# Layer with three-branch attention, spatial gating, memory cross-attention and gated feed-forward

A Trainium2 kernel in raw Bass, and a series of changes to it. Each change is traced through the code, then its result is given.

Weights arrive as numbered chunks in four `WRAW` slots; the scalar engine copies each into a high part `WH`, the GPSIMD engine subtracts to get the low part `WL`, and `panel` accumulates three matmuls per unit into one of two `LB` banks. A loop of `PAIRS` = 4 turns handles two heads per turn: scores go to the `SB` banks, the vector engine reduces them into `MN` and `PP`, the scalar engine exponentiates, transposes pass through `RB`, and the weighted values gather in `OB`. After the loop come the gated merge, cross-attention over the memory with `MH` = 4 heads, and the feed-forward part, their weight panels fed by operands split into high and low parts. Each engine runs its own instruction stream, and counting semaphores such as `s_done`, `s_free`, `r_free`, `o_done` and `o_free` order writers and readers. Many dependent steps within the vector engine are ordered by `dve_step`, whose running count `Steps` keeps and `chain` awaits.

## The inputs

The reference program's inputs, by name, type and shape:

~~~text
x: float32 [1, 512, 1024]
mem: float32 [1, 256, 1024]
norm_mix: float32 [1, 1024]
w_in: float32 [1, 1024, 2328]
w_cmp_k1: float32 [1, 2048, 128]
w_cmp_k2: float32 [1, 128, 64]
w_cmp_v1: float32 [1, 2048, 128]
w_cmp_v2: float32 [1, 128, 64]
pe_cmp_k: float32 [1, 32, 64]
pe_cmp_v: float32 [1, 32, 64]
ln_sgu: float32 [1, 512]
w_spatial: float32 [1, 4, 128, 128]
b_spatial: float32 [1, 4, 128]
w_proj_a: float32 [1, 512, 1024]
w_proj_b: float32 [1, 512, 1024]
w_merge: float32 [1, 1024, 2048]
b_merge: float32 [1, 2048]
w_out: float32 [1, 1024, 1024]
norm_mem_q: float32 [1, 1024]
norm_mem_kv: float32 [1, 1024]
w_mq: float32 [1, 1024, 512]
w_mkv: float32 [1, 1024, 1024]
w_mo: float32 [1, 512, 1024]
norm_ffn: float32 [1, 1024]
w_gate_up: float32 [1, 1024, 5632]
w_down: float32 [1, 2816, 1024]
norm_final: float32 [1024]
~~~

## The kernel

This version passes the check below. Parts that the changes do not touch are left out, as marked.

~~~python
from contextlib import ExitStack
import numpy as np
P = 128
T = 512
D = 1024
KT = D // P
TB = T // P
HD = 64
PAIRS = 4
NCMP = 31
CJ = 16
MEM = 256
MB = MEM // P
MH = 4
FT = 2816 // P
SLOTS = 4
CW = KT * P
C_MEM, N_MEM = 0, 8
C_IN = C_MEM + N_MEM
N_IN = 7
C_ATT = C_IN + N_IN
N_ATT = 4 * PAIRS
C_MRG = C_ATT + N_ATT
N_MRG = 20
C_OUT = C_MRG + N_MRG
C_MQ = C_OUT + KT
C_MO = C_MQ + MH
C_GU = C_MO + KT // 2
C_DN = C_GU + 2 * FT
NCHUNK = C_DN + 3 * KT
P_ATT = C_ATT
P_MRG = C_MRG
P_OUT = P_MRG + 28
P_MQ = P_OUT + KT
P_MO = P_MQ + MH
P_GU = P_MO + KT
P_DN = P_GU + 2 * FT
C_AB = [C_MRG + 4 + n for n in range(4)] + [C_MRG + 16 + n for n in range(4)]
P_AB = [P_MRG + 4 + 2 * n for n in range(4)] + [P_MRG + 20 + 2 * n for n in range(4)]
FREE_MQ = P_OUT
FREE_GU = FREE_MQ + MH
F_MEMRMS, F_XRMS, F_HID, F_CMP = 0, 1, 2, 3
F_ATT, F_PAIR = 4, 18
F_SGU = F_ATT + F_PAIR * PAIRS
F_QRMS = F_SGU + 4
F_CROSS = F_QRMS + 1
F_FRMS = F_CROSS + 2 * MH
F_ORMS = F_FRMS + 1
R_MEM, R_SLC, R_WIN, R_GATE = 0, 4, 5, 6
R_ATT, R_PAIR = 7, 16
R_CROSS = R_ATT + R_PAIR * PAIRS
KS, KW, VS, VW, KC_, VC_ = 0, 512, 1024, 1280, 1536, 1568
KVW = 1632
_cols = [("gmix", KT), ("gmem", KT), ("gq", KT), ("gf", KT), ("gfin", KT), ("bm", 2 * KT), ("lng", 4),
         ("slope", 8), ("valid", TB), ("eps", 1), ("eps4", 1), ("w2k", P), ("w2v", HD), ("pe", 64),
         ("ident", P), ("tri", P), ("tab", 640), ("ws", 4 * P)]
COL, NCOL = {}, 0
# ... lines 58 to 61 left out
MASKED = 1e32
SC_MEM = float(P) ** -0.5
GC, GA = 0.7978845608028654, 0.044715
def unit_off(qb):
    return P * qb * (qb + 1) // 2
def row_off(kb):
    return sum((TB - k) * P for k in range(kb))
class Steps:
    def __init__(self):
        self.base, self.k, self.turn = 0, 0, None
    def add(self):
        self.k += 1
        return 1
    def now(self):
        return self.base + self.k if self.turn is None else self.base + self.k + self.turn * self.per
    def enter(self, turn, per):
        self.base, self.k, self.turn, self.per = self.base + self.k, 0, turn, per
    def leave(self, turns):
        assert self.k == self.per, (self.k, self.per)
        self.base, self.k, self.turn = self.base + self.per * turns, 0, None
def build(nc, wpk, xT, memT, w1d, cst, bsp, out):
# ... lines 83 to 85 left out
    ALU, ACT, AX = mybir.AluOpType, mybir.ActivationFunctionType, mybir.AxisListType.X
    with ExitStack() as ctx:
        total = 52800
        arena = ctx.enter_context(nc.sbuf_tensor("arena", [P, total], F32))
        base = arena_base(nc, arena, total)
        def at(name, off, shape, dt=F32):
            n = int(np.prod(shape[1:]))
            assert off + n <= total, (name, off + n)
            return nc.alloc_sbuf_tensor_at(name, shape, dt, offset=base + 4 * off)
        def sem(name):
            return ctx.enter_context(nc.semaphore(name))
        o = 0
        WRAW = at("w_raw", o, [P, SLOTS, KT, P])
        WL = at("w_lo", o, [P, SLOTS, KT, P], F32R)
        o += SLOTS * CW
        WH = at("w_hi", o, [P, SLOTS, KT, P], F32R)
        o += SLOTS * CW
        XH = at("x_hi", o, [P, KT, T], F32R)
        OUTT = at("out_t", o, [P, KT, T])
        o += KT * T
        XL = at("x_lo", o, [P, KT, T], F32R)
        o += KT * T
        CST = at("cst", o, [P, NCOL])
        o += NCOL
        ONES = at("ones", o, [P, P]); o += P
        RS = at("rs", o, [P, T]); o += T
        RSM = at("rs_mem", o, [P, MEM]); o += MEM
        ACC = at("acc", o, [P, T]); o += T
        SQ = at("sq", o, [P, 2, T]); o += 2 * T
        Z = at("z", o, [P, 4, T]); o += 4 * T
        BH = at("bh", o, [P, 2 * KT]); o += 2 * KT
        BB = at("bb", o, [P, 4, P]); o += 4 * P
        GT = at("gt", o, [P, TB, 24]); o += TB * 24
        MN = at("mn", o, [P, 16]); o += 16
        DEN = at("den", o, [P, 16]); o += 16
        RD = at("rd", o, [P, 16]); o += 16
        MC = at("mc", o, [P, 2, TB]); o += 8
        DC = at("dc", o, [P, 2, TB]); o += 8
        RC = at("rc", o, [P, 2, TB]); o += 8
        HOLD = at("hold", o, [P, 16]); o += 16
        BN = at("bn", o, [P, TB, 6]); o += TB * 6
        BA = at("ba", o, [P, TB, 2]); o += TB * 2
        LS = at("ls", o, [P, TB]); o += 8
        z0 = o
        H = at("h", z0, [P, KT, T])
        U = at("u", z0, [P, 4, T])
        VT = at("v_tok", z0 + 2048, [P, TB, T])
        MK = at("mk", z0 + 4096, [P, MH, MEM])
        MV = at("mv", z0 + 5120, [P, MB, MH * P])
        z = z0 + 6144
        ONH = at("on_hi", z, [P, PAIRS, T], F32R)
        ONL = at("on_lo", z + 2048, [P, PAIRS, T], F32R)
        W1 = at("w1", z, [P, 2, CJ, P])
        OXH = at("ox_hi", z, [P, MH, T], F32R)
        OXL = at("ox_lo", z + 2048, [P, MH, T], F32R)
        SIG = at("sig", z + 4096, [P, 8, T])
        KC = at("kc", z + 4096, [P, 2, T])
        G = at("g", z + 5120, [P, 2, CJ, 2 * NCMP])
        HZ = at("hz", z + 7168, [P, 2, 4 * NCMP])
        P2 = at("p2", z + 4096, [P, 2, TB, MEM])
        PT2 = at("pt2", z + 6144, [P, 2, MB, T])
        KV = at("kv", z + 8192, [P, 2, KVW])
        KVS = at("kvs", z + 11456, [P, KVW])
        Q = at("q", z + 13088, [P, T])
        PP = at("pp", z + 13600, [P, 2, 1280])
        PT = at("pt", z + 16160, [P, 2, 1280])
        PC = at("pc", z + 18720, [P, 2, TB, 32])
        PCT = at("pct", z + 18976, [NCMP, 2, T])
        DN = at("dn", z + 20000, [P, 2, 640])
        MRAW = at("mem_raw", z + 8192, [P, KT, MEM])
        MSQ = at("mem_sq", z + 10240, [P, KT, MEM])
        MHH = at("mem_hi", z + 13600, [P, KT, MEM], F32R)
        MHL = at("mem_lo", z + 15648, [P, KT, MEM], F32R)
        OSH = at("os_hi", z + 8192, [P, 4, T], F32R)
        OSL = at("os_lo", z + 10240, [P, 4, T], F32R)
        MXH = at("mix_hi", z + 12288, [P, KT, T], F32R)
        MXL = at("mix_lo", z + 16384, [P, KT, T], F32R)
        HQ = at("hq", z + 20480, [P, 2, T])
        HH = at("hid_hi", z, [P, FT, T], F32R)
        HL = at("hid_lo", z + FT * T, [P, FT, T], F32R)
        def cc(name, a=0, b=None):
            c, w = COL[name]
            return CST[:, c + a:c + (w if b is None else b)]
        IDENT = cc("ident")
        LB = [ctx.enter_context(nc.psum_tensor(f"lin{i}", [P, T], F32)) for i in range(2)]
        SB = [ctx.enter_context(nc.psum_tensor(f"score{i}", [P, T], F32)) for i in range(3)]
        RB = [ctx.enter_context(nc.psum_tensor(f"turn{i}", [P, T], F32)) for i in range(2)]
        OB = ctx.enter_context(nc.psum_tensor("heads", [P, T], F32))
# ... lines 174 to 187 left out
        panel_free = sem("panel_free")
        s_done, s_free = sem("s_done"), sem("s_free")
        r_done, r_free = sem("r_done"), sem("r_free")
        o_done, o_free = sem("o_done"), sem("o_free")
        gelu_sq, gelu_arg, gelu_tanh, gelu_done = sem("gelu_sq"), sem("gelu_arg"), sem("gelu_tanh"), sem("gelu_done")
        g_ready = sem("g_ready")
        kv_staged, dn_staged = sem("kv_staged"), sem("dn_staged")
        cmp_arg, cmp_exp, cmp_ready = sem("cmp_arg"), sem("cmp_exp"), sem("cmp_ready")
        p_max, p_exp, p_ready = sem("p_max"), sem("p_exp"), sem("p_ready")
        sig_ready = sem("sig_ready")
        onhi_ready, onlo_ready = sem("onhi_ready"), sem("onlo_ready")
# ... lines 199 to 202 left out
        hid_ready, hidhi_ready, hidlo_ready = sem("hid_ready"), sem("hidhi_ready"), sem("hidlo_ready")
        dve_step = sem("dve_step")
        gates_ready = sem("gates_ready")
        out_ready, out_stored = sem("out_ready"), sem("out_stored")
        block = ctx.enter_context(nc.Block())
        def chunk_slot(i):
            return i % SLOTS
        @block.sync
        def _(sp):
            def load(i, s):
                sp.dma_start(WRAW[:, s, :, :], wpk[i].rearrange("p (u c) -> p u c", u=KT)).then_inc(w_loaded[s], 16)
# ... lines 214 to 228 left out
        def _(pool):
            pool.memset(ONES[:, :], 1.0 / D).then_inc(ones_ready, 1)
            def split(i, s):
                pool.wait_ge(hi_ready, i + 1)
                pool.tensor_tensor(WL[:, s, :, :], WRAW[:, s, :, :], WH[:, s, :, :].bitcast(F32),
                                   ALU.subtract).then_inc(lo_ready, 1)
            with pool.Fori(0, NCHUNK // SLOTS) as g:
                for s in range(SLOTS):
                    split(g * SLOTS + s, s)
            for i in range(NCHUNK // SLOTS * SLOTS, NCHUNK):
                split(i, i % SLOTS)
        @block.scalar
        def _(act):
# ... lines 242 to 247 left out
            def w_hi(i, s=None, turn=None):
                s = i % SLOTS if s is None else s
                act.wait_ge(w_loaded[s], 16 * (i // SLOTS + 1) if turn is None else turn)
                act.activation(WH[:, s, :, :], WRAW[:, s, :, :], ACT.Copy).then_inc(hi_ready, 1)
            def root(n, width, eps_bank, dst):
                act.wait_ge(s_done, n + 1)
                act.activation(dst, eps_bank[:, 0:width], ACT.Sqrt, bias=cc("eps")).then_inc(rms_ready, 1)
            def x_tile(n, gain, count):
                act.activation(XH[:, n, :], H[:, n, :], ACT.Copy, scale=gain).then_inc(xhi_ready, 1)
                if count >= 2:
                    act.wait_ge(acc_ready, count - 1)
                act.activation(SQ[:, count % 2, :], H[:, n, :], ACT.Square).then_inc(sq_ready, 1)
# ... lines 260 to 262 left out
            for k in range(KT):
                act.activation(MHH[:, k, :], MRAW[:, k, :], ACT.Copy, scale=cc("gmem", k, k + 1)).then_inc(memhi_ready, 1)
            w_hi(1)
            act.activation(MSQ[:, :, :], MRAW[:, :, :], ACT.Square).then_inc(memsq_ready, 1)
            w_hi(2)
            root(F_MEMRMS, MEM, SB[F_MEMRMS % 3], RSM[:, :])
            for i in range(N_MEM):
                w_hi(i + 3)
                act.wait_ge(x_loaded[i // 4], 16)
                x_tile(i, cc("gmix", i, i + 1), i)
                if i > 4:
                    n = i - 5
# ... lines 275 to 284 left out
            w_hi(14)
            act.wait_ge(s_free, F_HID + 1)
            act.activation(HZ[:, 1, :], HZ[:, 0, :], ACT.Square).then_inc(gelu_sq, 1)
            act.wait_ge(gelu_arg, 1)
            act.activation(HZ[:, 1, :], HZ[:, 1, :], ACT.Tanh, scale=GC).then_inc(gelu_tanh, 1)
            def turned_values(n, off):
                act.wait_ge(r_done, n + 1)
                for g in range(2):
                    ins = act.activation(KV[:, g, off:off + TB * HD].rearrange("p (b d) -> p b d", b=TB),
                                         RB[n % 2][:, :].rearrange("p (b g d) -> p g b d", b=TB, g=2)[:, g, :, :],
                                         ACT.Copy)
                ins.then_inc(r_free, 1)
# ... lines 297 to 299 left out
            w_hi(16)
            act.wait_ge(r_done, R_GATE + 1)
            act.activation(GT[:, :, :], RB[R_GATE % 2][:, 0:TB * 24].rearrange("p (b c) -> p b c", b=TB),
                           ACT.Tanh, scale=0.5).then_inc(r_free, 1)
            w_hi(17)
            with act.Fori(0, PAIRS) as c:
                pan, fil, tur = P_ATT + c * 4, F_ATT + c * F_PAIR, R_ATT + c * R_PAIR
                def ahead(k):
                    i = C_ATT + k + 3
                    w_hi(i, i % SLOTS, (i // SLOTS + 1) * 16 + c * 16)
                def exps(u):
                    for qb in range(TB):
                        act.wait_ge(s_free, fil + (2 + 4 * u + qb + 1))
                        w = (qb + 1) * P
                        sl = PP[:, u % 2, unit_off(qb):unit_off(qb) + w]
                        j = 4 * u + qb
                        ins = act.activation(sl, sl, ACT.Exp, bias=MN[:, j:j + 1], scale=-1.0,
                                             accum_out=DEN[:, j:j + 1])
                    ins.then_inc(p_exp, 1)
                def turned(u):
                    for f in range(3):
                        k = 2 + 3 * u + f + (2 if u >= 2 else 0)
                        act.wait_ge(r_done, tur + (k + 1))
                        bank = RB[(R_ATT + k) % 2]
                        pt = PT[:, u % 2, :]
                        if f == 0:
                            ins = act.activation(pt[:, 0:512], bank[:, 0:512], ACT.Copy)
                        elif f == 1:
                            act.activation(pt[:, row_off(1):row_off(1) + 384], bank[:, 0:384], ACT.Copy)
                            ins = act.activation(pt[:, row_off(3):row_off(3) + 128], bank[:, 384:512], ACT.Copy)
                        else:
                            ins = act.activation(pt[:, row_off(2):row_off(2) + 256], bank[:, 0:256], ACT.Copy)
                        ins.then_inc(r_free, 1)
                ahead(0)
                act.wait_ge(o_free, c + 1)
                act.wait_ge(gates_ready, 1)
                act.activation(KVS[:, :], KV[:, bass.ds(c // 2, 1), :].rearrange("p a n -> p (a n)"), ACT.Copy).then_inc(kv_staged, 1)
                for e in range(2):
                    sc, _ = COL["slope"]
                    ins = act.activation(DN[:, e, :], cc("tab"), ACT.Copy, scale=CST[:, bass.ds(c * 2 + (sc + e), 1)])
                ins.then_inc(dn_staged, 1)
                ahead(1)
                for e in range(2):
                    act.wait_ge(cmp_arg, c * 2 + (e + 1))
                    act.activation(PC[:, e, :, 0:NCMP], PC[:, e, :, 0:NCMP], ACT.Exp, scale=-1.0).then_inc(cmp_exp, 1)
                exps(0)
                act.wait_ge(panel_free, pan + 2)
# ... lines 347 to 370 left out
                sg = SIG[:, bass.ds(c, 1), :].rearrange("p a n -> p (a n)")
                act.activation(sg, sg, ACT.Tanh, scale=0.5, bias=BH[:, bass.ds(c, 1)]).then_inc(sig_ready, 1)
                turned(2)
                turned(3)
                act.wait_ge(o_done, c + 1)
                act.activation(ONH[:, bass.ds(c, 1), :].rearrange("p a n -> p (a n)"), OB[:, :], ACT.Copy).then_inc(onhi_ready, 1)
            act.wait_ge(ln_var, 1)
            act.activation(LS[:, :], BA[:, :, 1:2].rearrange("p b a -> p (b a)"), ACT.Sqrt, bias=cc("eps4")).then_inc(ln_std, 1)
            def gate_tile(sig, pan, chunk, col):
                act.wait_ge(panel_free, pan + 1)
                act.activation(SIG[:, sig, :], SIG[:, sig, :], ACT.Tanh, scale=0.5,
                               bias=BH[:, col:col + 1]).then_inc(sig_ready, 1)
                w_hi(chunk + 3)
            gate_tile(4, P_MRG, C_MRG, KT)
# ... lines 385 to 406 left out
                    act.wait_ge(h_ready, n + 1)
                    act.wait_ge(acc_ready, n + (KT - 1))
                    hn = H[:, bass.ds(n, 1), :].rearrange("p a n -> p (a n)")
                    act.activation(XH[:, bass.ds(n, 1), :].rearrange("p a n -> p (a n)"), hn, ACT.Copy,
                                   scale=CST[:, bass.ds(n + COL["gq"][0], 1)]).then_inc(xhi_ready, 1)
                    act.activation(SQ[:, k % 2, :], hn, ACT.Square).then_inc(sq_ready, 1)
                    i = C_OUT + 3 + k
                    w_hi(i, i % SLOTS, r * 16 + (i // SLOTS + 1) * 16)
            root(F_QRMS, T, SB[F_QRMS % 3], RS[:, :])
            def cross_exp(n):
                for qb in range(TB):
                    if qb % 2 == 0:
                        act.wait_ge(p_max, 2 * n + qb // 2 + 1)
                    j = 4 * (n % 2) + qb
                    bank = SB[(F_CROSS + 2 * n + qb // 2) % 3]
                    ins = act.activation(P2[:, n % 2, qb, :], bank[:, (qb % 2) * MEM:(qb % 2 + 1) * MEM], ACT.Exp,
                                         bias=MN[:, j:j + 1], scale=-1.0, accum_out=DEN[:, j:j + 1])
                    if qb % 2:
                        ins.then_inc(s_free, 1)
            def cross_turned(n):
                for b in range(MB):
                    k = R_CROSS + 2 * n + b
                    act.wait_ge(r_done, k + 1)
                    act.activation(PT2[:, n % 2, b, :], RB[k % 2][:, :], ACT.Copy).then_inc(r_free, 1)
            def cross_o(n):
                act.wait_ge(o_done, PAIRS + n + 1)
                act.activation(OXH[:, n, :], OB[:, :], ACT.Copy).then_inc(onhi_ready, 1)
            for n in range(MH):
                cross_exp(n)
                w_hi(C_MQ + n + 3)
# ... lines 437 to 441 left out
            for k in range(KT):
                n = k
                act.wait_ge(h_ready, KT + n + 1)
                act.activation(XH[:, n, :], H[:, n, :], ACT.Copy, scale=cc("gf", n, n + 1)).then_inc(xhi_ready, 1)
                act.wait_ge(acc_ready, 2 * KT + n - 1)
                act.activation(SQ[:, k % 2, :], H[:, n, :], ACT.Square).then_inc(sq_ready, 1)
# ... lines 448 to 470 left out
        def _(dve):
            st = Steps()
            def chain():
                dve.wait_ge(dve_step, st.now())
            def x_lo(n, gain, count):
                dve.wait_ge(xhi_ready, count + 1)
                dve.scalar_tensor_tensor(XL[:, n, :], H[:, n, :], gain, XH[:, n, :].bitcast(F32),
                                         ALU.mult, ALU.subtract).then_inc(xlo_ready, 1)
            def add_square(count, first, k2):
                dve.wait_ge(sq_ready, count + 1)
                if first:
                    dve.tensor_copy(ACC[:, :], SQ[:, k2, :]).then_inc(acc_ready, 1)
                else:
                    dve.wait_ge(acc_ready, count)
                    dve.tensor_tensor(ACC[:, :], ACC[:, :], SQ[:, k2, :], ALU.add).then_inc(acc_ready, 1)
            def inverse(n_root, dst):
                dve.wait_ge(rms_ready, n_root)
                dve.reciprocal(dst, dst).then_inc(s_free, 1)
            def times_rms(p, dst, w=T, rs=None, lo=0, hi=P, dlo=None):
                rs = RS if rs is None else rs
                return dve.tensor_tensor(dst, LB[p % 2][lo:hi, 0:w], rs[lo:hi, 0:w], ALU.mult)
            dve.wait_ge(cst_loaded, 16)
            for g in range(4):
                w = CST[:, COL["ws"][0] + g * P:COL["ws"][0] + (g + 1) * P]
                dve.tensor_tensor(w, w, cc("tri"), ALU.mult)
            dve.tensor_scalar(BH[:, :], cc("bm"), 0.5, None, ALU.mult).then_inc(o_free, 1)
            dve.wait_ge(mem_loaded, 16)
            for k in range(KT):
                dve.wait_ge(memhi_ready, k + 1)
                dve.scalar_tensor_tensor(MHL[:, k, :], MRAW[:, k, :], cc("gmem", k, k + 1), MHH[:, k, :].bitcast(F32),
                                         ALU.mult, ALU.subtract).then_inc(memlo_ready, 1)
            inverse(1, RSM[:, :])
            for i in range(N_MEM):
                dve.wait_ge(x_loaded[i // 4], 16)
                x_lo(i, cc("gmix", i, i + 1), i)
                add_square(i, i == 0, i % 2)
                dve.wait_ge(s_free, 1)
                dve.wait_ge(chunk_used, i + 1)
                if i < MH:
                    times_rms(i, MK[:, i, :], MEM, RSM).then_inc(panel_free, 1)
                else:
                    if i >= MH + 2:
                        dve.wait_ge(r_done, R_MEM + i - MH - 1)
                    times_rms(i, Z[:, i % 2, 0:MEM], MEM, RSM).then_inc(panel_free, 1)
            inverse(2, RS[:, :])
            dve.wait_ge(memlo_ready, KT)
            dve.memset(KV[:, :, KC_:KVW], 0.0).then_inc(dve_step, st.add())
            dve.wait_ge(s_free, F_XRMS + 1)
            for s in range(2):
                dve.wait_ge(chunk_used, C_IN + s + 1)
# ... lines 521 to 532 left out
            def keys_in(p, off):
                dve.wait_ge(chunk_used, p + 1)
                for g in range(2):
                    for half in range(2):
                        ins = dve.tensor_tensor(KV[half * HD:(half + 1) * HD, g, off:off + T],
                                                LB[p % 2][g * HD:(g + 1) * HD, :], RS[g * HD:(g + 1) * HD, :], ALU.mult)
                ins.then_inc(panel_free, 1)
# ... lines 540 to 543 left out
            dve.wait_ge(s_done, F_HID + 1)
            dve.tensor_copy(HZ[:, 0, :], SB[F_HID % 3][:, 0:4 * NCMP]).then_inc(s_free, 1)
            dve.wait_ge(gelu_sq, 1)
            dve.tensor_scalar(HZ[:, 1, :], HZ[:, 1, :], GA, 1.0, ALU.mult, ALU.add).then_inc(dve_step, st.add())
            chain()
            dve.tensor_tensor(HZ[:, 1, :], HZ[:, 1, :], HZ[:, 0, :], ALU.mult).then_inc(gelu_arg, 1)
# ... lines 550 to 553 left out
            for g in range(2):
                dve.tensor_scalar(KV[:, g, KC_:KC_ + NCMP], SB[F_CMP % 3][:, g * NCMP:(g + 1) * NCMP], 0.5, None, ALU.mult)
                ins = dve.tensor_scalar(KV[0:NCMP, g, VC_:VC_ + HD], SB[F_CMP % 3][0:NCMP, P + g * HD:P + (g + 1) * HD],
                                        0.5, None, ALU.mult)
            ins.then_inc(s_free, 1)
            dve.wait_ge(chunk_used, C_IN + 6)
            times_rms(C_IN + 5, Z[:, 3, :]).then_inc(panel_free, 1)
            dve.wait_ge(chunk_used, C_IN + 7)
            times_rms(C_IN + 6, Z[:, 0, :]).then_inc(panel_free, 1)
            dve.wait_ge(r_free, R_GATE + 1)
            dve.tensor_scalar(GT[:, :, :], GT[:, :, :], 0.5, 0.5, ALU.mult, ALU.add).then_inc(gates_ready, 1)
            with dve.Fori(0, PAIRS) as c:
                st.enter(c, 20)
                pan, fil = P_ATT + c * 4, F_ATT + c * F_PAIR
                def scores(u):
                    e = u // 2
                    for qb in range(TB):
                        k = 2 + 4 * u + qb
                        w = (qb + 1) * P
                        j = 4 * u + qb
                        dve.wait_ge(s_done, fil + (k + 1))
                        dve.memset(HOLD[:, j:j + 1], 0.0)
                        dve.tensor_tensor_reduce(PP[:, u % 2, unit_off(qb):unit_off(qb) + w],
                                                 SB[(F_ATT + k) % 3][:, 0:w], DN[:, e, 384 - P * qb:512], 1.0, 3e38,
                                                 ALU.add, ALU.min, MN[:, j:j + 1]).then_inc(s_free, 1)
                def weigh(u):
                    e, br = u // 2, u % 2
                    dve.wait_ge(p_exp, c * 4 + (u + 1))
                    dve.reciprocal(RD[:, 4 * u:4 * u + 4], DEN[:, 4 * u:4 * u + 4]).then_inc(dve_step, st.add())
                    chain()
                    gate = GT[:, :, bass.ds(c * 6 + (3 * e + 1 + br), 1)].rearrange("p b a -> p (b a)")
                    dve.tensor_tensor(RD[:, 4 * u:4 * u + 4], RD[:, 4 * u:4 * u + 4], gate, ALU.mult).then_inc(dve_step, st.add())
                    chain()
                    for qb in range(TB):
                        sl = PP[:, u % 2, unit_off(qb):unit_off(qb) + (qb + 1) * P]
                        ins = dve.tensor_scalar(sl, sl, RD[:, 4 * u + qb:4 * u + qb + 1], None, ALU.mult)
                    ins.then_inc(p_ready, 1)
                def gelu_a(n, z):
                    dve.wait_ge(gelu_sq, n)
                    dve.tensor_scalar(Z[:, z + 1, :], Z[:, z + 1, :], GA, 1.0, ALU.mult, ALU.add).then_inc(dve_step, st.add())
                    chain()
                    dve.tensor_tensor(Z[:, z + 1, :], Z[:, z + 1, :], Z[:, z, :], ALU.mult).then_inc(gelu_arg, 1)
# ... lines 596 to 601 left out
                for e in range(2):
                    dve.wait_ge(s_done, fil + (e + 1))
                    pc = PC[:, e, :, 0:NCMP]
                    dve.tensor_tensor(pc, SB[(F_ATT + e) % 3][:, 0:P].rearrange("p (b i) -> p b i", b=TB)[:, :, 0:NCMP],
                                      DN[:, e, 512:640].rearrange("p (b i) -> p b i", b=TB)[:, :, 0:NCMP],
                                      ALU.add).then_inc(s_free, 1)
                    dve.wait_ge(s_free, fil + (e + 1))
                    dve.tensor_reduce(MC[:, e, :], pc, AX, ALU.min).then_inc(dve_step, st.add())
                    chain()
                    dve.tensor_tensor(pc, pc, MC[:, e, :].unsqueeze(2).broadcast_to((P, TB, NCMP)), ALU.subtract).then_inc(cmp_arg, 1)
                scores(0)
                gelu_a(c * 2 + 2, 0)
                for e in range(2):
                    dve.wait_ge(cmp_exp, c * 2 + (e + 1))
                    pc = PC[:, e, :, 0:NCMP]
                    dve.tensor_reduce(DC[:, e, :], pc, AX, ALU.add).then_inc(dve_step, st.add())
                    chain()
                    dve.reciprocal(RC[:, e, :], DC[:, e, :]).then_inc(dve_step, st.add())
                    chain()
                    gate = GT[:, :, bass.ds(c * 6 + 3 * e, 1)].rearrange("p b a -> p (b a)")
                    dve.tensor_tensor(RC[:, e, :], RC[:, e, :], gate, ALU.mult).then_inc(dve_step, st.add())
                    chain()
                    dve.tensor_tensor(RC[:, e, :], RC[:, e, :], cc("valid"), ALU.mult).then_inc(dve_step, st.add())
                    chain()
                    dve.tensor_tensor(pc, pc, RC[:, e, :].unsqueeze(2).broadcast_to((P, TB, NCMP)), ALU.mult).then_inc(cmp_ready, 1)
# ... lines 627 to 644 left out
                dve.tensor_tensor(ONL[:, bass.ds(c, 1), :].rearrange("p a n -> p (a n)"), OB[:, :],
                                  ONH[:, bass.ds(c, 1), :].rearrange("p a n -> p (a n)").bitcast(F32),
                                  ALU.subtract).then_inc(o_free, 1)
            st.leave(PAIRS)
            dve.wait_ge(r_free, R_CROSS)
            for b in range(TB):
                ins = dve.bn_stats(BN[:, b, :], VT[:, b, :])
            ins.then_inc(dve_step, st.add())
            chain()
            for b in range(TB):
                ins = dve.bn_aggr(BA[:, b, :], BN[:, b, :])
            ins.then_inc(ln_var, 1)
            dve.wait_ge(ln_std, 1)
            dve.reciprocal(LS[:, :], LS[:, :]).then_inc(dve_step, st.add())
            chain()
            for b in range(TB):
                dve.tensor_scalar(VT[:, b, :], VT[:, b, :], BA[:, b, 0:1], LS[:, b:b + 1], ALU.subtract,
                                  ALU.mult).then_inc(vn_ready, 1)
            def gate_in(sig, pan, chunk):
                dve.wait_ge(chunk_used, chunk + 1)
                times_rms(pan, SIG[:, sig, :]).then_inc(panel_free, 1)
# ... lines 666 to 668 left out
            for g in range(4):
                n = F_SGU + g
                dve.wait_ge(s_done, n + 1)
                dve.scalar_tensor_tensor(Z[:, 0, :].rearrange("p (b t) -> p b t", b=TB), SB[n % 3][:, :].rearrange("p (b t) -> p b t", b=TB),
                                         cc("lng", g, g + 1), BB[:, g, :].unsqueeze(1).broadcast_to((P, TB, P)),
                                         ALU.mult, ALU.add).then_inc(s_free, 1)
                dve.wait_ge(s_free, n + 1)
                if g >= 2:
                    dve.wait_ge(oshi_ready, g - 1)
# ... lines 678 to 682 left out
            for half in range(2):
                for k in range(4):
                    n = 4 * half + k
                    pan = P_AB[n]
                    dve.wait_ge(sig_ready, PAIRS + 4 + 8 * half)
                    dve.wait_ge(panel_half, n + 1)
                    dve.scalar_tensor_tensor(Z[:, 2 * (k % 2), :], SIG[:, k, :], 1.0, LB[pan % 2][:, :], ALU.add, ALU.mult).then_inc(panel_free, 1)
# ... lines 690 to 701 left out
            def clear_sum():
                dve.memset(ACC[:, :], 0.0).then_inc(dve_step, st.add())
                chain()
            clear_sum()
# ... lines 706 to 721 left out
            inverse(3, RS[:, :])
            dve.wait_ge(s_free, F_QRMS + 1)
            def cross_q(n):
                dve.wait_ge(chunk_used, C_MQ + n + 1)
                dve.scalar_tensor_tensor(HQ[:, n % 2, :], LB[(P_MQ + n) % 2][:, :], -SC_MEM, RS[:, :],
                                         ALU.mult, ALU.mult).then_inc(panel_free, 1)
            def cross_max(n):
                for f in range(2):
                    k = F_CROSS + 2 * n + f
                    dve.wait_ge(s_done, k + 1)
                    j = 4 * (n % 2) + 2 * f
                    dve.tensor_reduce(MN[:, j:j + 2], SB[k % 3][:, :].rearrange("p (b m) -> p b m", b=2), AX,
                                      ALU.min).then_inc(p_max, 1)
            def cross_weigh(n):
                dve.wait_ge(s_free, F_CROSS + 2 * n + 2)
                j = 4 * (n % 2)
                dve.reciprocal(RD[:, j:j + 4], DEN[:, j:j + 4]).then_inc(dve_step, st.add())
                chain()
                for qb in range(TB):
                    ins = dve.tensor_scalar(P2[:, n % 2, qb, :], P2[:, n % 2, qb, :], RD[:, j + qb:j + qb + 1], None, ALU.mult)
                ins.then_inc(p_ready, 1)
            def cross_o_lo(n):
                dve.wait_ge(onhi_ready, PAIRS + n + 1)
                dve.tensor_tensor(OXL[:, n, :], OB[:, :], OXH[:, n, :].bitcast(F32), ALU.subtract).then_inc(o_free, 1)
            cross_q(0)
            for n in range(MH):
# ... lines 748 to 765 left out
            inverse(4, RS[:, :])
            dve.wait_ge(s_free, F_FRMS + 1)
            st_g = FREE_GU
            with dve.Fori(0, FT // 2) as r:
                st.enter(r, 2)
                for k in range(2):
# ... lines 772 to 775 left out
                    dve.wait_ge(act_tanh, j + 1)
                    dve.scalar_tensor_tensor(zt, zt, 1.0, zg, ALU.add, ALU.mult).then_inc(dve_step, st.add())
                    dve.wait_ge(chunk_used, r * 4 + (C_GU + 2 * k + 2))
                    times_rms(P_GU + 2 * k + 1, zu).then_inc(panel_free, 1)
# ... lines 780 to 792 left out
            inverse(5, RS[:, :])
            dve.wait_ge(s_free, F_ORMS + 1)
            for n in range(KT):
                dve.scalar_tensor_tensor(OUTT[:, n, :], H[:, n, :], cc("gfin", n, n + 1), RS[:, :],
                                         ALU.mult, ALU.mult).then_inc(out_ready, 1)
        @block.tensor
        def _(pe):
# ... lines 800 to 814 left out
            def panel(i, bank, units, w=T, shift=None, first=True, last=True, done=None):
                s = i % SLOTS
                pe.wait_ge(lo_ready, i + 1 if shift is None else shift + (i + 1))
                for m, (u, hi, lo) in enumerate(units):
                    end = last and m == len(units) - 1
                    dst = LB[bank][:, 0:w]
                    pe.matmul(dst, WH[:, s, u, :], hi, start=first and m == 0, stop=False)
                    pe.matmul(dst, WH[:, s, u, :], lo, start=False, stop=False)
                    ins = pe.matmul(dst, WL[:, s, u, :], hi, start=False, stop=end)
                ins.then_inc(chunk_used if done is None else done, 1)
            def free(p):
                s, v = bank_free(p)
                if s is not None:
                    pe.wait_ge(s, v)
            X = [(k, XH[:, k, :], XL[:, k, :]) for k in range(KT)]
            def s_bank(n, turn=None):
                if n >= 3:
                    pe.wait_ge(s_free, n - 2 if turn is None else turn * F_PAIR + (n - 2))
                return SB[n % 3]
            def r_bank(n, turn=None):
                if n >= 2:
                    pe.wait_ge(r_free, n - 1 if turn is None else turn * R_PAIR + (n - 1))
                return RB[n % 2]
            def mean_square(n, count):
                pe.wait_ge(acc_ready, count)
                pe.matmul(s_bank(n)[:, :], ONES[:, :], ACC[:, :], start=True, stop=True).then_inc(s_done, 1)
            M = [(k, MHH[:, k, :], MHL[:, k, :]) for k in range(KT)]
            pe.wait_ge(ones_ready, 1)
            def memory_turn(n):
                pe.wait_ge(panel_free, MH + n + 1)
                bank = r_bank(R_MEM + n)
                for b in range(MB):
                    ins = pe.transpose(bank[:, b * P:(b + 1) * P], Z[:, n % 2, b * P:(b + 1) * P], IDENT)
                ins.then_inc(r_done, 1)
# ... lines 849 to 862 left out
            def turn_values(n, p, z):
                pe.wait_ge(panel_free, p + 1)
                bank = r_bank(n)
                for b in range(TB):
                    ins = pe.transpose(bank[:, b * P:(b + 1) * P], Z[:, z, b * P:(b + 1) * P], IDENT)
                ins.then_inc(r_done, 1)
# ... lines 869 to 900 left out
                def att_panel(k):
                    p = P_ATT + k
                    pe.wait_ge(panel_free, c * 4 + (p - 1))
                    panel(C_ATT + k, p % 2, X, shift=c * 4)
                def scores(u):
                    e, off = u // 2, (KS, KW)[u % 2]
                    for qb in range(TB):
                        bank = s_bank(F_ATT + 2 + 4 * u + qb, c)
                        w = (qb + 1) * P
                        pe.matmul(bank[:, 0:w], Q[e * HD:(e + 1) * HD, qb * P:(qb + 1) * P],
                                  KVS[e * HD:(e + 1) * HD, off:off + w], start=True, stop=True).then_inc(s_done, 1)
# ... lines 912 to 923 left out
                def values(u):
                    e, off = u // 2, (VS, VW)[u % 2]
                    for f, kbs in enumerate(((0,), (1, 3), (2,))):
                        k = R_ATT + 2 + 3 * u + f + (2 if u >= 2 else 0)
                        pe.wait_ge(r_free, c * R_PAIR + (k + 1))
                        for kb in kbs:
                            ins = pe.matmul(OB[e * HD:(e + 1) * HD, kb * P:T], KVS[:, off + kb * HD:off + (kb + 1) * HD],
                                            PT[:, u % 2, row_off(kb):row_off(kb) + (TB - kb) * P],
                                            start=False, stop=u % 2 == 1 and kb == 2, skip_group_check=True)
                    if u == 3:
                        ins.then_inc(o_done, 1)
# ... lines 935 to 975 left out
            def x_panel(i, p):
                free(p)
                panel(i, p % 2, X)
            def two_panels(n):
                free(P_AB[n])
                panel(C_AB[n], P_AB[n] % 2, [(k, ONH[:, k, :], ONL[:, k, :]) for k in range(4)], done=panel_half)
                free(P_AB[n] + 1)
                panel(C_AB[n], (P_AB[n] + 1) % 2, [(4 + k, OSH[:, k, :], OSL[:, k, :]) for k in range(4)])
            for k in range(4):
                x_panel(C_MRG + k, P_MRG + k)
                if k == 1:
                    pe.wait_ge(vn_ready, TB)
                    for g in range(4):
                        bank = s_bank(F_SGU + g)
                        ws, _ = COL["ws"]
                        for b in range(TB):
                            ins = pe.matmul(bank[:, b * P:(b + 1) * P], VT[:, b, g * P:(g + 1) * P],
                                            CST[:, ws + g * P:ws + (g + 1) * P], start=True, stop=True)
                        ins.then_inc(s_done, 1)
            pe.wait_ge(o_free, PAIRS + 1)
            pe.wait_ge(oslo_ready, 4)
            for n in range(4):
                two_panels(n)
            for k in range(8):
                x_panel(C_MRG + 8 + k, P_MRG + 12 + k)
            for n in range(4, 8):
                two_panels(n)
            MX = [(k, MXH[:, k, :], MXL[:, k, :]) for k in range(KT)]
            pe.wait_ge(mixlo_ready, KT)
            for j in range(KT):
                free(P_OUT + j)
                panel(C_OUT + j, (P_OUT + j) % 2, MX)
            def cross_scores(n):
                pe.wait_ge(panel_free, FREE_MQ + n + 1)
                for f in range(2):
                    bank = s_bank(F_CROSS + 2 * n + f)
                    for b in range(2):
                        qb = 2 * f + b
                        ins = pe.matmul(bank[:, b * MEM:(b + 1) * MEM], HQ[:, n % 2, qb * P:(qb + 1) * P], MK[:, n, :],
                                        start=True, stop=True)
                    ins.then_inc(s_done, 1)
            def cross_turn(n):
                pe.wait_ge(p_ready, 16 + n + 1)
                for b in range(MB):
                    bank = r_bank(R_CROSS + 2 * n + b)
                    for qb in range(TB):
                        ins = pe.transpose(bank[:, qb * P:(qb + 1) * P], P2[:, n % 2, qb, b * P:(b + 1) * P], IDENT)
                    ins.then_inc(r_done, 1)
            def cross_values(n):
                pe.wait_ge(o_free, PAIRS + n + 1)
                for b in range(MB):
                    pe.wait_ge(r_free, R_CROSS + 2 * n + b + 1)
                    ins = pe.matmul(OB[:, :], MV[:, b, n * P:(n + 1) * P], PT2[:, n % 2, b, :], start=b == 0, stop=b == MB - 1)
                ins.then_inc(o_done, 1)
            def mq_panel(n):
                free(P_MQ + n)
                panel(C_MQ + n, (P_MQ + n) % 2, X)
            pe.wait_ge(xlo_ready, 2 * KT)
            mq_panel(0)
            mean_square(F_QRMS, 2 * KT)
            mq_panel(1)
            cross_scores(0)
            mq_panel(2)
            cross_turn(0)
            cross_scores(1)
            cross_values(0)
            mq_panel(3)
            cross_turn(1)
            cross_scores(2)
            cross_values(1)
            cross_turn(2)
            cross_scores(3)
            cross_values(2)
            cross_turn(3)
            cross_values(3)
            pe.wait_ge(o_free, PAIRS + MH + 1)
            for m in range(KT // 2):
                for b in range(2):
                    free(P_MO + 2 * m + b)
                    panel(C_MO + m, (P_MO + b) % 2, [(4 * b + k, OXH[:, k, :], OXL[:, k, :]) for k in range(4)],
                          done=panel_half if b == 0 else None)
            pe.wait_ge(xlo_ready, 3 * KT)
            for j in range(2):
                free(P_GU + j)
                panel(C_GU + j, (P_GU + j) % 2, X)
                if j == 0:
                    mean_square(F_FRMS, 3 * KT)
            for j in range(2, 4):
# ... lines 1064 to 1070 left out
            HID = [(k % KT, HH[:, k, :], HL[:, k, :]) for k in range(FT)]
            def down(n, shift=None):
                for m in range(3):
                    panel(C_DN + 3 * n + m, (P_DN + n) % 2, HID[KT * m:KT * (m + 1)], shift=shift,
                          first=m == 0, last=m == 2)
# ... lines 1076 to 1082 left out
def arena_base(nc, arena, total):
    return nc.sbuf_base - 4 * total
def kernel(**inputs):
# ... lines 1086 to 1089 left out
    def tiles(w):
        k, n = w.shape
        return w.reshape(k // P, P, n // P, P).transpose(2, 1, 0, 3)
# ... lines 1093 to 1102 left out
    def put(x, u0=0):
        nonlocal at
        pack[at, :, u0:u0 + x.shape[1]] = x
        at += 1
# ... lines 1107 to 1110 left out
    put(tiles(gates)[0])
    for c in range(PAIRS):
        put(win[c])
        put(win[10 + c])
# ... lines 1115 to 1125 left out
    for n in range(8):
        put(wo[n])
    for n in range(MH):
        put(mq[n])
    for m in range(4):
# ... lines 1131 to 1140 left out
    def col(name, a):
        c, w = COL[name]
        cst[:a.shape[0], c:c + w] = a.reshape(a.shape[0], w)
    def by_tile(v):
        return v.reshape(-1, P).T
# ... lines 1146 to 1181 left out
    args = [nc.dram_tensor(n, a.shape, dt, kind="ExternalInput").ap() for n, a in arrays.items()]
    out = nc.dram_tensor("out", (P, KT, T), dt, kind="ExternalOutput").ap()
# ... lines 1184 to 1187 left out
~~~

## The check

Each version is built for the chip and then run in the instruction-level simulator with its race detector on. The run must end, and the outputs must be finite and agree with the reference within bounds. A version can fail by a data race (a PSUM bank conflict among them), a semaphore race, a deadlock, NaN or inf, wrong values, a read of memory that it has not written, or a refusal by the build. The simulator fills memory that was never written with NaN and refuses most reads of bytes that still belong to an earlier tile.

## Change 1, to the kernel above

~~~diff
--- before.py
+++ after.py
@@ -1048,7 +1048,7 @@
             cross_values(2)
             cross_turn(3)
             cross_values(3)
-            pe.wait_ge(o_free, PAIRS + MH + 1)
+            pe.wait_ge(o_free, PAIRS + MH)
             for m in range(KT // 2):
                 for b in range(2):
                     free(P_MO + 2 * m + b)
~~~

The change lowers the `o_free` count that the tensor engine awaits before its `C_MO` panels from `PAIRS + MH + 1` to `PAIRS + MH`. Two things are to be checked: whether `cross_o_lo(3)` has finished writing `OXL[:, 3, :]` before a panel reads it, and whether the waits in `free` and `panel` order those panels after the last reads of the `LB` banks they overwrite.

`o_free` gets 1 from the `BH` write, one per pair from the `ONL` write (5 in all), then one per head from `cross_o_lo(n)`: 6, 7, 8, 9. The new count `PAIRS + MH` is 8, which `cross_o_lo(2)` reaches. `cross_values(3)` has already awaited `PAIRS + n + 1` = 8, so the wait is met when PE arrives.

`cross_values(3)` itself raises `o_done` to 8, and that count releases `cross_o(3)` on the scalar engine to write `OXH[:, 3, :]`; `cross_o_lo(3)` then follows on `onhi_ready` 8. PE meanwhile goes on to the first `C_MO` panel, whose unit `k` = 3 reads `OXH[:, 3, :]` and `OXL[:, 3, :]`.

For the `LB` banks, `cross_scores(3)` has awaited `panel_free` at `FREE_MQ + 4`, so all four `cross_q` reads are over. In `panel`, `lo_ready` 64 stands for chunk 63, which `w_hi(C_MQ + n + 3)` converts at `n` = 1, two heads too early. The scalar engine's write of `OXH[:, 3, :]` and PE's read of it are therefore unordered, a data race.

Verdict: it fails with a data race.

Result: the version failed with a data race.

~~~text
RaceCondition: Single-core race (core 0)
WRITE(ox_hi_83) without proper synchronization with prior op READ(ox_hi_83) which is PE instruction #2037, but this WRITE is only synchronized with PE instructions through #2025.
Prior Instruction I-3788 :  PE Matmult out=[dt.float32@lin1_set:[[512, 128], [1, 512]]] in=[dt.float32r@ox_hi_83_set+1536:[[2048, 128], [1, 512]], dt.float32r@w_lo_50_set+3456:[[4096, 128], [1, 128]]] start_tensor_calc=False stop_tensor_calc=True tile_size=(128, 128) tile_position=(0, 0)  update:S[panel_half]++1
Current Instruction I-816 : ACT Activation wait:S[o_done]>=8 out=[dt.float32r@ox_hi_83_set+1536:[[2048, 128], [1, 512]]] in=[dt.float32@heads_set:[[512, 128], [1, 512]], 0, 1, 0] func=ActivationFunctionType.Copy  update:S[onhi_ready]++1
~~~

## Change 2, to the kernel above

~~~diff
--- before.py
+++ after.py
@@ -572,7 +572,7 @@
                         w = (qb + 1) * P
                         j = 4 * u + qb
                         dve.wait_ge(s_done, fil + (k + 1))
-                        dve.memset(HOLD[:, j:j + 1], 0.0)
+                        dve.memset(MN[:, j:j + 1], 0.0)
                         dve.tensor_tensor_reduce(PP[:, u % 2, unit_off(qb):unit_off(qb) + w],
                                                  SB[(F_ATT + k) % 3][:, 0:w], DN[:, e, 384 - P * qb:512], 1.0, 3e38,
                                                  ALU.add, ALU.min, MN[:, j:j + 1]).then_inc(s_free, 1)
~~~

The change makes the memset in the vector engine's `scores` clear `MN[:, j:j + 1]`, the column the following `tensor_tensor_reduce` writes, instead of `HOLD`. Two things are to be checked: whether the memset and the reduction write `MN` in program order without a wait between them, and whether `exps` of the previous pair has finished reading that column before the memset clears it.

In turn 0 with `u` = 0 and `qb` = 0, the memset writes zero to column 0 of `MN`, and the `tensor_tensor_reduce` behind it writes its minimum to the same column. `dve.wait_ge(s_done, fil + (k + 1))` stands in front of the memset. The memset carries no `then_inc`, so its end is counted in neither `dve_step` nor `s_free`, and the reduction follows it directly. The Trainium skill's page on VectorE says that the drain between two vector instructions is a start-to-start gap and not a data-visibility fence. Its measurements are of reads after writes; the check asks for an order between two writes as well. Program order alone does not give one here.

For the previous pair, `exps(u)` raises `p_exp` on its fourth `Exp`, and `weigh(u)` awaits `c * 4 + (u + 1)`. `cross_turn` counts `p_ready` from 16, so four `weigh` calls belong to each turn, and the last awaits every read of the 16 columns. That reuse is ordered.

What remains is two unordered vector-engine writes to one `MN` column, a data race in the first turn.

Verdict: it fails with a data race.

Result: the version failed with a data race.

~~~text
RaceCondition: Single-core race (core 0)
WRITE(mn_65) without proper synchronization with prior op WRITE(mn_65) which is DVE instruction #87, but this WRITE is only synchronized with DVE instructions through #85.
Prior Instruction I-1184 : DVE Memset wait:S[s_done]>=R[DVE_tmp_1181] out=[dt.float32@mn_65_set:[[16, 128], [1, 1]]] mode=Const constant=0 
Current Instruction I-1185 : DVE TENSOR_TENSOR_REDUCE_ADD_MIN out=[dt.float32@pp_94_set:[[2560, 128], [1, 128]], dt.float32@mn_65_set:[[16, 128], [1, 1]]] in=[dt.float32@score0_set:[[512, 128], [1, 128]], dt.float32@dn_98_set+384:[[1280, 128], [1, 128]], 300000000000000000000000000000000000000, 1] isa_opcode=174 verify=True op_name=TENSOR_TENSOR_REDUCE_ADD_MIN rd1_en=True subdim=0 shape=CustomDveShape.TTSS imm2=0.0 row=1 perf_max=0 stateful=False 
~~~

## Change 3, to the kernel above

~~~diff
--- before.py
+++ after.py
@@ -309,7 +309,7 @@
                     w_hi(i, i % SLOTS, (i // SLOTS + 1) * 16 + c * 16)
                 def exps(u):
                     for qb in range(TB):
-                        act.wait_ge(s_free, fil + (2 + 4 * u + qb + 1))
+                        act.wait_ge(p_max, c * 16 + (4 * u + qb + 1))
                         w = (qb + 1) * P
                         sl = PP[:, u % 2, unit_off(qb):unit_off(qb) + w]
                         j = 4 * u + qb
@@ -572,7 +572,7 @@
                         w = (qb + 1) * P
                         j = 4 * u + qb
                         dve.wait_ge(s_done, fil + (k + 1))
-                        dve.memset(HOLD[:, j:j + 1], 0.0)
+                        dve.memset(MN[:, j:j + 1], 0.0)
                         dve.tensor_tensor_reduce(PP[:, u % 2, unit_off(qb):unit_off(qb) + w],
                                                  SB[(F_ATT + k) % 3][:, 0:w], DN[:, e, 384 - P * qb:512], 1.0, 3e38,
                                                  ALU.add, ALU.min, MN[:, j:j + 1]).then_inc(s_free, 1)
@@ -1022,7 +1022,7 @@
                         ins = pe.transpose(bank[:, qb * P:(qb + 1) * P], P2[:, n % 2, qb, b * P:(b + 1) * P], IDENT)
                     ins.then_inc(r_done, 1)
             def cross_values(n):
-                pe.wait_ge(o_free, PAIRS + n + 1)
+                pe.wait_ge(o_free, PAIRS + n)
                 for b in range(MB):
                     pe.wait_ge(r_free, R_CROSS + 2 * n + b + 1)
                     ins = pe.matmul(OB[:, :], MV[:, b, n * P:(n + 1) * P], PT2[:, n % 2, b, :], start=b == 0, stop=b == MB - 1)
~~~

The change makes `exps` wait on `p_max` instead of `s_free`, points the memset in `scores` at `MN` instead of `HOLD`, and lowers the `o_free` count in `cross_values` by one. Two things are to be checked: whether the last reads of `OB` finish before `cross_values` overwrites it, and whether `p_max` receives enough increments during the pair loop to reach each count `exps` awaits.

`o_free` stands at 5 after the `BH` write and four `ONL` writes, and `cross_o_lo(n)` adds one each. At `n` = 3 `cross_values` now awaits 7, which `cross_o_lo(1)` reaches, while the read of `OB` by `cross_o_lo(2)` is count 8. The count is one short, but it is used only after the pair loop.

`exps(0)` in turn 0 awaits `p_max` 1. The reduction in `scores` signals `s_free`; `cross_max` signals `p_max`, two per head, after the loop. To leave the loop the vector engine needs `p_exp` 1 in `weigh(0)`, which comes from `exps(0)`: a closed circle, and a second fault.

The vector engine meets another fault earlier. In turn 0, at `qb` = 0, `scores(0)` needs only `s_done` 7 from PE. It then issues the memset of `MN[:, 0:1]`, with no increment, and straight behind it the reduction that writes `MN[:, 0:1]`. No wait separates the two, and vector program order is not a fence. Both writes are issued before the closed circle can park that engine, so the race on `MN` comes first.

Verdict: it fails with a data race.

Result: the version failed with a data race.

~~~text
RaceCondition: Single-core race (core 0)
WRITE(mn_65) without proper synchronization with prior op WRITE(mn_65) which is DVE instruction #87, but this WRITE is only synchronized with DVE instructions through #85.
Prior Instruction I-1164 : DVE Memset wait:S[s_done]>=R[DVE_tmp_1161] out=[dt.float32@mn_65_set:[[16, 128], [1, 1]]] mode=Const constant=0 
Current Instruction I-1165 : DVE TENSOR_TENSOR_REDUCE_ADD_MIN out=[dt.float32@pp_94_set:[[2560, 128], [1, 128]], dt.float32@mn_65_set:[[16, 128], [1, 1]]] in=[dt.float32@score0_set:[[512, 128], [1, 128]], dt.float32@dn_98_set+384:[[1280, 128], [1, 128]], 300000000000000000000000000000000000000, 1] isa_opcode=174 verify=True op_name=TENSOR_TENSOR_REDUCE_ADD_MIN rd1_en=True subdim=0 shape=CustomDveShape.TTSS imm2=0.0 row=1 perf_max=0 stateful=False 
~~~

## Change 4, to the kernel above

~~~diff
--- before.py
+++ after.py
@@ -331,7 +331,7 @@
                             ins = act.activation(pt[:, row_off(2):row_off(2) + 256], bank[:, 0:256], ACT.Copy)
                         ins.then_inc(r_free, 1)
                 ahead(0)
-                act.wait_ge(o_free, c + 1)
+                act.wait_ge(o_free, c)
                 act.wait_ge(gates_ready, 1)
                 act.activation(KVS[:, :], KV[:, bass.ds(c // 2, 1), :].rearrange("p a n -> p (a n)"), ACT.Copy).then_inc(kv_staged, 1)
                 for e in range(2):
@@ -493,7 +493,7 @@
             for g in range(4):
                 w = CST[:, COL["ws"][0] + g * P:COL["ws"][0] + (g + 1) * P]
                 dve.tensor_tensor(w, w, cc("tri"), ALU.mult)
-            dve.tensor_scalar(BH[:, :], cc("bm"), 0.5, None, ALU.mult).then_inc(o_free, 1)
+            dve.tensor_scalar(BH[:, :], cc("bm"), 0.5, None, ALU.mult).then_inc(dve_step, st.add())
             dve.wait_ge(mem_loaded, 16)
             for k in range(KT):
                 dve.wait_ge(memhi_ready, k + 1)
@@ -992,7 +992,7 @@
                             ins = pe.matmul(bank[:, b * P:(b + 1) * P], VT[:, b, g * P:(g + 1) * P],
                                             CST[:, ws + g * P:ws + (g + 1) * P], start=True, stop=True)
                         ins.then_inc(s_done, 1)
-            pe.wait_ge(o_free, PAIRS + 1)
+            pe.wait_ge(o_free, PAIRS)
             pe.wait_ge(oslo_ready, 4)
             for n in range(4):
                 two_panels(n)
@@ -1022,7 +1022,7 @@
                         ins = pe.transpose(bank[:, qb * P:(qb + 1) * P], P2[:, n % 2, qb, b * P:(b + 1) * P], IDENT)
                     ins.then_inc(r_done, 1)
             def cross_values(n):
-                pe.wait_ge(o_free, PAIRS + n + 1)
+                pe.wait_ge(o_free, PAIRS + n)
                 for b in range(MB):
                     pe.wait_ge(r_free, R_CROSS + 2 * n + b + 1)
                     ins = pe.matmul(OB[:, :], MV[:, b, n * P:(n + 1) * P], PT2[:, n % 2, b, :], start=b == 0, stop=b == MB - 1)
@@ -1048,7 +1048,7 @@
             cross_values(2)
             cross_turn(3)
             cross_values(3)
-            pe.wait_ge(o_free, PAIRS + MH + 1)
+            pe.wait_ge(o_free, PAIRS + MH)
             for m in range(KT // 2):
                 for b in range(2):
                     free(P_MO + 2 * m + b)
~~~

The change moves the increment on the `BH` write from `o_free` to `dve_step` and lowers the shown `o_free` waits by one. Two things are to be checked: whether each `o_free` wait still stands for the same finished read of `OB` or write of `ONL` or `OXL`, and whether the `BH` write is still ordered before its first `Tanh` reader and counted by every `chain`.

`o_free` is now raised by the `ONL` write of each turn, 1 to 4, and by `cross_o_lo(n)`, 5 to 8. In turn `c` the scalar engine awaits `c`, the `ONL` write of pair `c - 1`; in turn 0 no pair has used `OB`. `PAIRS` = 4 before `two_panels` means all four `ONL` slices are written. `cross_values(n)` awaits 4 + `n`: the fourth `ONL` write for `n` = 0, otherwise `cross_o_lo(n - 1)`, each the last reader of `OB`. `PAIRS + MH` = 8 is `cross_o_lo(3)`. Each wait lost exactly the one that `BH` used to supply.

The `BH` write calls `st.add()` before any `chain`, so its one is part of every `st.now()`. It precedes `st.enter(c, 20)` and goes into `base`, leaving the 20 per turn as they were.

The `chain()` between the two `HZ` steps awaits every increment so far, `BH` included. Only afterwards does the vector engine write `GT` and raise `gates_ready`, which the scalar engine awaits in each turn before the `Tanh` with `bias=BH[:, bass.ds(c, 1)]`. `BH` is finished by then.

Verdict: it passes the check.

Result: the version passed the check.
